# A change to a kernel

A Trainium2 kernel in Tile. Each change is traced through the code before it is run; then its result is given, and at the end why.

## The inputs

From the reference program:

~~~python
D_MODEL = 1024
BATCH = 1
SEQ = 1024
DEPTH = 1
DEC_BATCH = 1
DEC_SEQ = 1024
PAST_LEN = 128
N_META = 16
GRID_W = 64
HEAD_DIM = 64
N_Q_HEADS = 8
N_KV_HEADS = 2
ATTN_WIDTH = N_Q_HEADS * HEAD_DIM
KV_WIDTH = N_KV_HEADS * HEAD_DIM
LRU_WIDTH = D_MODEL - ATTN_WIDTH
LRU_BLOCKS = 8
LRU_BLOCK_W = LRU_WIDTH // LRU_BLOCKS
IN_WIDTH = ATTN_WIDTH + 2 * KV_WIDTH + 2 * LRU_WIDTH
CONV_W = 4
CONV_LEFT = 2
LRU_C = 8.0
ROPE_AXIS_DIM = HEAD_DIM // 2
ROPE_THETA = 10000.0
Q_BLOCK = 128
FFN_HIDDEN = -(-8 * D_MODEL // (3 * 256)) * 256
EPS = 1e-6
kernel_name = "hymba_griffin_axial_gqa_encoder"
_drawn_inputs = setup_inputs
def setup_inputs(seed: int = 0) -> dict:
    key = jax.random.key(seed)
    ks = jax.random.split(key, 24)
    f32 = jnp.float32
    nrm = lambda k, shape, scale: scale * jax.random.normal(k, shape, f32)
    gain = lambda k, shape: 1.0 + 0.02 * jax.random.normal(k, shape, f32)
    u = jax.random.uniform(ks[14], (DEPTH, 2, LRU_WIDTH), f32, minval=0.9, maxval=0.999)
    s = u ** (1.0 / LRU_C)
    lru_lam = jnp.log(s) - jnp.log1p(-s)
    return {
        "x_prompt": jax.random.normal(ks[0], (BATCH, SEQ, D_MODEL), f32),
        "x_sample": jax.random.normal(ks[1], (DEC_BATCH, DEC_SEQ, D_MODEL), f32),
        "meta_tokens": nrm(ks[2], (N_META, D_MODEL), 1.0),
        "norm_mix_g": gain(ks[3], (DEPTH, D_MODEL)),
        "w_in": nrm(ks[4], (DEPTH, D_MODEL, IN_WIDTH), D_MODEL ** -0.5),
        "q_norm_g": gain(ks[5], (DEPTH, HEAD_DIM)),
        "k_norm_g": gain(ks[6], (DEPTH, HEAD_DIM)),
        "conv_w": nrm(ks[7], (DEPTH, CONV_W, LRU_WIDTH), CONV_W ** -0.5),
        "conv_b": nrm(ks[8], (DEPTH, LRU_WIDTH), 0.01),
        "lru_w_a": nrm(ks[9], (DEPTH, 2, LRU_BLOCKS, LRU_BLOCK_W, LRU_BLOCK_W), LRU_BLOCK_W ** -0.5),
        "lru_b_a": nrm(ks[10], (DEPTH, 2, LRU_WIDTH), 0.01),
        "lru_w_x": nrm(ks[11], (DEPTH, 2, LRU_BLOCKS, LRU_BLOCK_W, LRU_BLOCK_W), LRU_BLOCK_W ** -0.5),
        "lru_b_x": nrm(ks[12], (DEPTH, 2, LRU_WIDTH), 0.01),
        "lru_lam": lru_lam,
        "attn_out_g": gain(ks[15], (DEPTH, ATTN_WIDTH)),
        "lru_out_g": gain(ks[16], (DEPTH, LRU_WIDTH)),
        "w_out": nrm(ks[17], (DEPTH, D_MODEL, D_MODEL), D_MODEL ** -0.5),
        "norm_ffn_g": gain(ks[18], (DEPTH, D_MODEL)),
        "w_gate_up": nrm(ks[19], (DEPTH, D_MODEL, 2 * FFN_HIDDEN), D_MODEL ** -0.5),
        "w_down": nrm(ks[20], (DEPTH, FFN_HIDDEN, D_MODEL), FFN_HIDDEN ** -0.5),
        "final_norm_g": gain(ks[21], (D_MODEL,)),
    }
def setup_inputs(seed=0):
    import zlib
    import numpy as np
    out = dict(_drawn_inputs(seed))
    spreads = {}
    factors = {'q_norm_g': 4.66,
     'k_norm_g': 4.675,
     'lru_b_a': 21.95,
     'lru_b_x': 8.0,
     'attn_out_g': 14.993,
     'lru_out_g': 15.025,
     'norm_ffn_g': 5.18,
     'final_norm_g': 7.489}
    for name, (base, spread) in spreads.items():
        noise = np.random.default_rng([zlib.crc32(name.encode()), seed]).standard_normal(out[name].shape)
        drawn = base * np.exp(spread * noise) if base else spread * noise
        out[name] = __import__('jax').numpy.asarray(drawn.astype(out[name].dtype))
    for name, factor in factors.items():
        out[name] = (out[name] * factor).astype(out[name].dtype)
    return out
~~~

## The kernel

This version passes the check below. Parts that the changes do not touch are left out, as marked.

~~~python
import itertools
from contextlib import ExitStack
import concourse.bass as bass
import concourse.tile as tile
from concourse import mybir
from concourse._compat import with_exitstack
from concourse.masks import make_identity
F32 = mybir.dt.float32
F32R = mybir.dt.float32r
AF = mybir.ActivationFunctionType
ALU = mybir.AluOpType
AX = mybir.AxisListType
PSUM = bass.MemoryType.PSUM
P = 128
D = 1024
KD = D // P
NT = 1024
TT = NT // P
NM = 16
L = NT + NM
HD = 64
NH = 8
NKV = 2
LW = 512
CT = LW // P
# ... lines 26 to 39 left out
class Engine:
# ... lines 41 to 48 left out
    def __init__(self, eng, kind, plan):
        self.eng, self.kind, self.plan, self.free, self.sqrt = eng, kind, plan, 0.0, False
        self.cold, self.win, self.busy = True, 0, 0.0
    def clock(self, start, cost):
        while start >= (self.win + 1) * self.WINDOW:
# ... lines 54 to 59 left out
    def __getattr__(self, op):
        fn = getattr(self.eng, op)
        def emit(*args, **kw):
# ... lines 63 to 68 left out
            ins = [a for a in aps if not any(a is o for o in aps[:1])]
# ... lines 70 to 101 left out
class Plan:
    LEAD = 0.3
    def __init__(self):
        self.now = self.end = self.dma = 0.0
        self.depth = 0
        self.tasks = []
        self.tiles = {}
        self.slots = {}
        self.last = {}
        self.bufs = {"rope_sm": 1, "_sm_": 4, "_ps_d_": 3}
    @staticmethod
    def key(ap):
        dims = list(ap.ap)
        lo = ap.offset % dims[0][0] if dims[0][0] else ap.offset
        hi = lo + 1
        for st, n in dims[1:]:
            if st > 0:
                hi += st * (n - 1)
            else:
                lo += st * (n - 1)
        p0 = ap.offset // dims[0][0] if dims[0][0] else 0
        st, n = dims[1] if len(dims) > 2 else (0, 1)
        w = hi - lo - st * (n - 1)
        if not (w < st and n > 1):
            st, n, w = 0, 1, hi - lo
        return ap.tensor, (lo, hi, p0, p0 + dims[0][1], st, n, w)
# ... lines 128 to 135 left out
    def slot_free(self, tile):
        names = self.slots.get(tile.cap_key, ())
        n = next((n for tag, n in self.bufs.items() if tag in str(tile.cap_key)), 1)
        return self.last[names[-n]] if len(names) >= n else 0.0
    def ready(self, ins, outs):
        t = 0.0
        for aps, k in ((ins, 0), (outs, 1)):
            for ap in aps:
# ... lines 144 to 147 left out
                if d is None:
# ... lines 149 to 151 left out
                for other, v in d.items():
# ... lines 153 to 155 left out
    def done(self, ins, outs, end):
        self.end = max(self.end, end)
        for aps, k in ((ins, 1), (outs, 0)):
            for ap in aps:
# ... lines 160 to 162 left out
                if tile.name not in self.tiles:
                    self.slots.setdefault(tile.cap_key, []).append(tile.name)
# ... lines 165 to 167 left out
    def pace(self, start):
        while True:
# ... lines 170 to 174 left out
    def spawn(self, g, wait=0.0):
        self.tasks.append([self.now + wait, g])
        return g
    def tick(self, us=0.0):
        self.now += us
        for e in list(self.tasks):
            if e[0] <= self.now + 1e-6:
                end, self.end = self.end, 0.0
                self.depth += 1
                try:
                    wait = next(e[1])
                    e[0] = max(self.now + 0.05, self.end - self.LEAD) if wait is None else self.now + wait
# ... lines 187 to 190 left out
    def live(self, *gs):
        return any(e[1] is g for e in self.tasks for g in gs)
# ... lines 193 to 195 left out
    def wait_for(self, cond):
        while not cond():
            self.idle()
    def finish(self, *gs):
        self.wait_for(lambda: not self.live(*gs))
    def drain(self):
        while self.tasks:
            self.finish(*[e[1] for e in self.tasks])
@with_exitstack
def hymba_kernel(ctx, tc, ins, outs, dbg=None):
# ... lines 206 to 210 left out
    spawn, tick, live, wait_for, finish, drain = (
        plan.spawn, plan.tick, plan.live, plan.wait_for, plan.finish, plan.drain)
    sb = ctx.enter_context(tc.tile_pool(name="sb", bufs=1))
    ctx.enter_context(tc.manual_schedule())
    def slot(tag, shape, dt=F32, name=None):
        return sb.tile(shape, dt, tag=tag, name=name or tag)
    def fv(ap):
        return ap.bitcast(F32)
    def dump(name, ap):
        if dbg is not None and name in dbg:
# ... lines 221 to 227 left out
    sm = ctx.enter_context(tc.tile_pool(name="sm", bufs=4))
# ... lines 229 to 231 left out
    meta_lru = sb.tile([P, CT, NM], F32, name="meta_lru")
    convw = sb.tile([P, CT, 4], F32, name="convw")
    convb = sb.tile([P, CT], F32, name="convb")
    hb_a = sb.tile([P, 2, CT], F32, name="hb_a")
    hb_x = sb.tile([P, 2, CT], F32, name="hb_x")
    c2 = sb.tile([P, 2, CT], F32, name="c2")
    c2n = sb.tile([P, 2, CT], F32, name="c2n")
    c2d = sb.tile([P, 2, CT], F32, name="c2d")
    g_att = sb.tile([P, CT], F32, name="g_att")
    g_lru = sb.tile([P, CT], F32, name="g_lru")
# ... lines 242 to 285 left out
                    sync.dma_start(out=dst[:, d, :], in_=ins[nm][0, d].rearrange("(c p) -> p c", p=P))
        yield 42.0
        dve.tensor_scalar(hb_a, hb_a, 0.5, None, ALU.mult)
        dve.tensor_scalar(hb_x, hb_x, 0.5, None, ALU.mult)
        w = lambda i: arena[:, 264 + 8 * i:272 + 8 * i].rearrange("p (d c) -> p d c", d=2)
        ab, e, t, t2, acc, mx = (w(i) for i in range(6))
        dve.scalar_tensor_tensor(ab, lam, -1.0, lam, ALU.mult, ALU.max)
        act.activation(e, ab, AF.Exp, scale=-1.0)
        dve.tensor_scalar(t, e, 2.0, None, ALU.add)
        dve.reciprocal(t, t)
        dve.tensor_tensor(t, t, e, ALU.mult)
        dve.tensor_tensor(t2, t, t, ALU.mult)
        dve.memset(acc, 1.0 / 19.0)
        for k in range(8, -1, -1):
            dve.tensor_tensor(acc, acc, t2, ALU.mult)
            dve.tensor_scalar(acc, acc, 1.0 / (2 * k + 1), None, ALU.add)
            yield 0.6
        dve.tensor_tensor(acc, acc, t, ALU.mult)
        dve.tensor_scalar(mx, lam, -1.0, 0.0, ALU.mult, ALU.max)
        dve.scalar_tensor_tensor(acc, acc, 2.0, mx, ALU.mult, ALU.add)
        dve.tensor_scalar(c2, acc, -0.5 * LRU_C, None, ALU.mult)
        dve.tensor_scalar(c2n, acc, 0.5 * LRU_C, None, ALU.mult)
        dve.tensor_scalar(c2d, acc, -1.0 * LRU_C, None, ALU.mult)
    def rstd(src_ss, n, width, cols=1):
        ms = sm.tile([P, cols], F32, tag=f"ms{cols}", name="ms")
        pool.tensor_scalar(ms[:n], src_ss, 1.0 / width, EPS, ALU.mult, ALU.add)
        r = sm.tile([P, cols], F32, tag=f"rs{cols}", name="rs")
        pool.tensor_tensor(r[:n], ms[:n], negh[:n, :cols], ALU.pow)
        return r
    class WStream:
        def __init__(self, items, lo_eng, hi_dve=False):
            self.hi_dve = hi_dve
            self.items = items
            self.n_load = 0
            self.n_split = 0
            self.raw = {}
            self.out = {}
            self.lo_eng = lo_eng
        def load(self):
            i = self.n_load
            if i >= len(self.items):
                return
            self.n_load += 1
            raw = slot(f"wr{i % 2}", [P, 4, 256], name="wraw")
            for dst, src in self.items[i]:
                sync.dma_start(out=raw[:, :, dst], in_=src)
            self.raw[i] = raw
        def split(self, hi=None, lo=None):
            i = self.n_split
            if i >= len(self.items):
                return
            self.n_split += 1
            raw = self.raw.pop(i)
            hi = slot(f"wh{i % 2}", [P, 4, 256], F32R, name="whi") if hi is None else hi
            lo = slot(f"wl{i % 2}", [P, 4, 256], F32R, name="wlo") if lo is None else lo
            if self.hi_dve and 4 <= i < 10:
                dve.tensor_copy(hi, raw)
            else:
                act.copy(hi, raw)
            self.lo_eng(i).tensor_tensor(lo, raw, fv(hi), ALU.subtract)
            self.out[i] = (hi, lo)
        def prime(self, n_split=1):
            self.load()
            self.load()
            for _ in range(n_split):
                self.split()
        def take(self, i, ahead=True):
            if ahead:
                while self.n_split < min(i + 2, len(self.items)):
                    self.split()
                    self.load()
            return self.out.pop(i)
    def wcols(w, kh, c0, n):
        return w[kh * 512:(kh + 1) * 512, c0:c0 + n].rearrange("(k p) c -> p k c", p=P)
    def mm3(out, lh, ll, rh, rl, first, last):
        pe.matmul(out, lhsT=lh, rhs=rh, start=first, stop=False)
        pe.matmul(out, lhsT=lh, rhs=rl, start=False, stop=False)
        pe.matmul(out, lhsT=ll, rhs=rh, start=False, stop=last)
    def chain(*gs):
        for g in gs:
            yield from g
    S_Q = [f"s{i}" for i in range(4)]
    S_Z = [f"s{i}" for i in range(4, 8)]
    S_K, S_C, S_CH, S_CL, S_XIN, S_GW, S_GR = (f"s{i}" for i in range(10, 17))
    w_in = ins["w_in"][0]
# ... lines 371 to 373 left out
        act.activation(dst[:n], src[:n], AF.Square, accum_out=ss[:n])
        yield
        r = rstd(ss[:n], n, D)
        yield
        dve.scalar_tensor_tensor(dst[:n], src[:n], r[:n], g_b[:n], ALU.mult, ALU.mult)
    def trans_half(mk, xn, xs, c0, n, hf):
        tp = mk([P, 4, P], "tp")
        for i in range(4):
            k = hf * 4 + i
            pe.transpose(tp[:, i, :n], xn[:n, k * P:(k + 1) * P], idf[:n, :n])
        hi, lo = xs[hf][:, :, c0:c0 + n], xs[2 + hf][:, :, c0:c0 + n]
        act.copy(hi, tp[:, :, :n])
        dve.tensor_tensor(lo, tp[:, :, :n], fv(hi), ALU.subtract)
    class Trunk:
        pass
    def p1_begin(T, b):
        T.x = ins["x"][b]
        kv = [[(slice(0, 256), wcols(w_in, kh, 512, 256))] for kh in range(2)]
        items = []
        for ct in range(CT):
            for kh in range(2):
                items.append([
                    (slice(0, 128), wcols(w_in, kh, 768 + ct * P, P)),
                    (slice(128, 256), wcols(w_in, kh, 1280 + ct * P, P)),
                ])
        items[2 * b:2 * b] = kv
        for c0 in (0, 256):
            for kh in range(2):
                items.append([(slice(0, 256), wcols(w_in, kh, c0, 256))])
        T.ws = WStream(items, lambda i: pool if i >= (4 if b else 2) else dve, True)
        T.xa, T.xb = (("XH0", "XL0"), ("XH1", "XL1"))[::1 if b == 0 else -1]
        T.xs = [None] * 4
        T.g = sm.tile([P, D], F32, tag="rope", name="gmix", bufs=1)
        T.xt = {}
        T.xn = {}
    def xs_alloc(T, hf):
        for i, tag in enumerate((T.xa, T.xb)[hf]):
            T.xs[hf + 2 * i] = slot(tag, [P, 4, L], F32R, name="xs" + tag)
    XT_TAGS, XN_TAGS = [S_CH, S_CL] + S_Q[0:2], [S_XIN, S_GW] + S_Q[2:4]
    def xload(T, t):
        T.xt[t] = slot(XT_TAGS[t % 4], [P, D], name="xt")
        sync.dma_start(out=T.xt[t], in_=T.x[t * P:(t + 1) * P, :])
    def xnorm(T, t):
        T.xn[t] = slot(XN_TAGS[t % 4], [P, D], name="xn")
        yield from norm_task(T.xt.pop(t), T.xn[t], T.g, P)
        if t + 4 < TT:
            xload(T, t + 4)
    def xload_all(T, ts):
        for t in ts:
            if t in (4, 5):
                if t == 4:
                    T.xv = slot("V", [P, 2, D], name="xv")
                T.xn[t] = T.xv[:, t - 4]
            else:
                T.xn[t] = slot((S_CH, S_CL, "s2", "s3", None, None, S_XIN, S_GW)[t], [P, D], name="xn")
            sync.dma_start(out=T.xn[t], in_=T.x[t * P:(t + 1) * P, :])
    def xnorm_all(T, ts, mk):
        for t in ts:
            ss = sm.tile([P, 2], F32, tag="ssf", name="ssx")
# ... lines 433 to 442 left out
    def xtrans_all(T, hf, ts, mk, gap):
        for t in ts:
            while t not in T.xdone:
# ... lines 446 to 448 left out
    def p1(T, b):
        T.st = ExitStack()
# ... lines 451 to 453 left out
        T.tset, T.ti = (0, 1, 2), 0
# ... lines 455 to 462 left out
        def next_t():
            t = last_t.get(T.tset[(T.ti + 1) % len(T.tset)])
            return 0.0 if t is None else plan.last.get(t.name, 0.0) - plan.now
        T.bank, T.bank_t = bank, bank_t
        ws, xs = T.ws, T.xs
# ... lines 468 to 472 left out
        def norm_rope(ps, dst, C, S, nt, H, tmp, prev, done):
            n = nt * H * HD
            while live(*prev):
# ... lines 476 to 490 left out
            done.append(1)
            while b == 0 and not T.rope_k:
# ... lines 493 to 510 left out
            done.append(2)
# ... lines 512 to 521 left out
        def q_rope(qc, t, tmp):
            dst = qtok[t // 2][:, :, qc * 256:qc * 256 + 256]
            yield from norm_rope(dst, dst, ropeC["q"][:, t:t + 2, :], ropeS["q"][:, t:t + 2, :], 2, 4,
                                 tmp, [], r_done[(qc, t)])
        def q_ropes():
            while (0, 0) not in r_done or b == 0 and live(rp):
                yield
            yield from q_rope(0, 0, rope_tmp(lambda: slot(S_GR, [P, D], name="ropet")))
            while live(*lru_tasks):
                yield
            for qc, t, j in ((1, 0, 0), (0, 2, 6), (1, 2, 13), (0, 4, 20), (1, 4, 27), (0, 6, 35), (1, 6, 43)):
                while (qc, t) not in r_done or T.n_sub < j:
                    yield
                yield from q_rope(qc, t, rope_tmp(lambda: sm.tile([P, D], F32, tag="rope", name="ropet", bufs=1)))
        def kv_post(ps, t, nt, tmp, prev):
# ... lines 537 to 540 left out
            yield from norm_rope(ps[:, :, 0:128], ktok[:, t:t + nt, :], ropeC["k"][:, t:t + nt, :],
# ... lines 542 to 564 left out
        def tok_half(ps, c0, n, wh, wl, hf, first, last):
            for k in range(4):
                xh, xl = xk(hf * 4 + k)
                mm3(ps, xh[:, c0:c0 + n], xl[:, c0:c0 + n], wh[:, k, :], wl[:, k, :],
                    first and k == 0, last and k == 3)
        def q_mm(qc, wbase, order, ready):
            banks = []
            for kh in range(2):
                wh, wl = ws.take(wbase + kh)
                for t in range(TT):
                    i = t // 2
                    if kh == 0 and t % 2 == 0:
                        ready(order[i])
                        banks.append(bank(order[i], [P, 2, 256], "qp"))
                    tok_half(banks[i][:, t % 2, :], NM + t * P, P, wh, wl, kh,
                             kh == 0 and t % 2 == 0, kh == 1 and t % 2 == 1)
                    if t % 2 == 1 and kh == 1:
                        if not qtok:
                            wait_for(lambda: CT - 1 in live_g)
                            qtok.extend(slot(S_Q[i], [P, 2, 512], name=f"qtok{i}") for i in range(4))
                        spawn(q_post(banks[i], t - 1, qc))
# ... lines 586 to 589 left out
        NB_ = L + NT
# ... lines 591 to 593 left out
        def xin_of(ct):
            if ct == len(xins) and ct < 2:
                xin = slot(("s0", S_XIN)[ct], [P, L + 4], name="xin")
                pool.memset(xin[:, 0:2], 0.0)
                pool.memset(xin[:, L + 2:L + 3], 0.0)
                xins.append(xin)
                css.append(slot(("s1", S_C)[ct], [P, L], name="c"))
            return xins[ct % 2]
        def lru_buffers():
            arena = B_["arena"] = slot("H", [P, 8192], name="arena")
            B_["la"], B_["lv"], B_["lw"] = (arena[:, i * NB_:(i + 1) * NB_] for i in range(3))
            more = slot("s2", [P, 2, 512], name="ltr")
# ... lines 606 to 612 left out
        def gw_load(ct):
            for e in range(2):
                for i, nm in enumerate(("lru_w_a", "lru_w_x")):
# ... lines 616 to 618 left out
        def gate_task(ct, d, c0, c1):
            arena, la, lv, lw, ltr, ch, cl, gwt = (B_[k] for k in ("arena", "la", "lv", "lw", "ltr", "ch", "cl", "gwt"))
            n = c1 - c0
            o = c0 if d == 0 else NT + c0
            if n == NM:
                tr = arena[:, 8192 - NM:]
            else:
                tr = ltr[cnt[0] % (5 if ct < CT - 1 else 3)]
                cnt[0] += 1
            a, v, w_ = la[:, o:o + n], lv[:, o:o + n], lw[:, o:o + n]
            for i, (dst, hb) in enumerate(((tr, hb_a), (v, hb_x))):
                while next_t() > 0.1:
# ... lines 631 to 653 left out
        def lru_task(ct):
            while b == 0 and live(lr):
                yield
            live_c[ct] = spawn(conv_task(ct))
            while live(live_c[ct]) or T.n_g < ct:
                yield
            if ct == 0:
                while T.n_mm < 1 or b == 1 and live(T.after):
# ... lines 662 to 669 left out
            if ct + 1 < CT:
# ... lines 671 to 675 left out
            for i, (d, c0, c1) in enumerate([(0, 0, NM), (0, NM, NM + 512), (0, NM + 512, L),
                                             (1, NM + 512, L), (1, NM, NM + 512)]):
                if ct and i == 0:
                    while ct - 1 not in live_f or live(live_f[ct - 1]):
                        yield
                if ct and i == 3:
                    while ct - 1 not in live_r or live(live_r[ct - 1]):
                        yield
                while ct == CT - 1 and i > 3 and live(live_g[ct][i - 3]):
                    yield
                live_g[ct].append(spawn(gate_task(ct, d, c0, c1)))
                if i:
                    yield
            while live(*live_g[ct]):
# ... lines 690 to 695 left out
            while ct == 0 and (T.n_kv == 0 or live(*r0_tasks)):
                yield
            rec = sm.tile([P, NT], F32, tag="rope", name="rec", bufs=1)
            mul = pool if ct < CT - 1 else dve
# ... lines 700 to 705 left out
            def rev():
# ... lines 707 to 712 left out
                (pool if ct < CT - 1 else dve).tensor_tensor(rec, rec, lv[:, sr], ALU.add)
            live_f[ct] = spawn(fwd())
            live_r[ct] = spawn(rev())
            yield
            while live(live_f[ct], live_r[ct], *live_z[ct]):
# ... lines 718 to 732 left out
        T.n_g = T.n_mm = T.n_kv = 0
        class LruMM:
            def __init__(self, ct, w):
                self.ct, self.w = ct, w
                self.o = {}
            def cols(self, ai):
                return lin_chunks[ai] if ai < NPIN else (NM + 512 * (ai - NPIN), NM + 512 * (ai - NPIN + 1))
            def piece(self, ai, kh, evac=True):
# ... lines 741 to 745 left out
                wh, wl = self.w[kh]
                ws_ = slice(0, P) if lin else slice(P, 2 * P)
                for k in range(4):
                    xh, xl = xk(kh * 4 + k)
                    mm3(o, wh[:, k, ws_], wl[:, k, ws_], xh[:, c0:c1], xl[:, c0:c1], kh == 0 and k == 0, kh == 1 and k == 3)
# ... lines 751 to 755 left out
            def evac(self, ai):
# ... lines 757 to 761 left out
                if lin:
# ... lines 763 to 769 left out
                    if c1 == L:
                        lru_tasks.append(spawn(lru_task(ct)))
                else:
                    if ct not in z:
                        finish(*r0_tasks)
                        z[ct] = slot(S_Z[ct], [P, NT], name=f"z{ct}")
                    live_z.setdefault(ct, []).append(spawn(gelu_task(ct, o, c0 - NM)))
# ... lines 777 to 779 left out
            def rest(self, pins=range(NPIN)):
                for ais in (pins, range(NPIN, NPIN + 2)):
                    for kh in range(2):
                        for ai in ais:
                            self.piece(ai, kh)
                        if kh == 0 and ais is not pins:
                            ws.split()
                            ws.load()
                ws.split()
                ws.load()
                T.n_mm = self.ct + 1
        first = ws.take(0, False), ws.take(1, False)
        def xm_task():
# ... lines 793 to 795 left out
            yield from norm_task(xm, xmn, T.g, NM)
# ... lines 797 to 799 left out
        def split_task(bufs):
            for hi, lo in bufs:
                ws.split(hi, lo)
                ws.load()
                yield
        def kv_mm(t, tag, w, tmp):
# ... lines 806 to 810 left out
            r_tasks.append(spawn(kv_post(kp, t, 1, lambda n: (tmp[:, 0], tmp[:, 1]), [])))
        if b == 0:
# ... lines 813 to 817 left out
            xm = spawn(xm_task(), 9.0)
            early = spawn(split_task(second), 12.0)
            setup = slot(S_Z[3], [P, 1024], name="setup")
            rp, lr = spawn(setup_rope(T, setup)), spawn(setup_lru(setup), 20.0)
            nx = T.nx
            for t in range(TT + 1):
                if t + 2 < TT:
                    nx.append(spawn(xnorm(T, t + 2)))
# ... lines 826 to 844 left out
            mm0.both(2)
            for ai in range(NPIN):
                mm0.evac(ai)
            mp = bank("t0", [NM, 256], "mp")
            for kh in range(2):
                tok_half(mp, 0, NM, *first[kh], kh, kh == 0, kh == 1)
            r_tasks.append(spawn(kv_meta_post(mp)))
        else:
            second = [tuple(slot(tag, [P, 4, 256], F32R, name="wkv") for tag in tags)
                      for tags in (("s6", "s7"), ("s3", "s5"))]
            early = spawn(split_task(second))
            mm0 = LruMM(0, first)
        mm0.rest(() if b == 0 else range(NPIN))
        if b == 1:
            finish(early)
            ktmp = sm.tile([P, 4, 2, P], F32, tag="rope", name="kropet", bufs=1)
            for t in range(TT):
                if t > 3:
                    finish(r_tasks[t - 4])
                for _ in kv_mm(t, ("a2", "a0", "a1", "d0")[t % 4], second, ktmp[:, t % 4]):
                    pass
        r0_tasks = list(r_tasks)
        T.n_kv = TT
        for ct in range(1, CT):
            LruMM(ct, (ws.take(2 + 2 * ct, False), ws.take(3 + 2 * ct, False))).rest()
        def z_task():
            while live(T.k_task) or not T.go:
                yield
            zw = T.zw = [slot(t, [P, CT, NT], F32R, name="zw") for t in T.xa]
            zs = T.zs = slot("wl0", [P, NT], name="zs")
            zq = slot("wh0", [P, NT], name="zq")
            for ct in range(CT):
                while live(lru_tasks[ct]):
                    yield
                act.mul(zw[0][:, ct], z[ct], g_lru[:, ct:ct + 1])
                act.activation(zs if ct == 0 else zq, z[ct], AF.Square)
                yield
                dve.scalar_tensor_tensor(zw[1][:, ct], z[ct], g_lru[:, ct:ct + 1], fv(zw[0][:, ct]),
                                         ALU.mult, ALU.subtract)
                yield
                if ct:
                    dve.tensor_tensor(zs, zs, zq, ALU.add)
                T.n_z = ct + 1
                yield
        def h_task():
            while live(T.k_task, *lru_tasks):
                yield
            T.h = slot("H", [P, TT, D], name="h")
            for t in range(TT):
                sync.dma_start(out=T.h[:, t, :], in_=T.x[t * P:(t + 1) * P, :])
        def k_prep():
            while T.n_g < CT:
                yield
            T.kh = kh_ = [slot(t, [P, L], F32R, name="kh") for t in (S_C, S_CH)]
            T.kl = kl_ = [slot(t, [P, L], F32R, name="kl") for t in (S_CL, S_GW)]
            tps = []
            for c0 in (0, 512, 1024):
                tp = bank(f"a{c0 // 512}", [P, 512], "ktp")
                tps.append(tp)
                if c0 < NT:
# ... lines 905 to 910 left out
            for i, tp in enumerate(tps):
                cc = slice(i * 512, min(i * 512 + 512, L))
                n = cc.stop - cc.start
                for v in range(NKV):
                    same = slice(v * HD, (v + 1) * HD)
                    act.copy(kh_[v][same, cc], tp[same, :n])
                    parts.append((v, same, slice((1 - v) * HD, (2 - v) * HD), cc, tp[same, :n]))
# ... lines 918 to 921 left out
        T.n_z = T.n_sub = 0
        T.go = False
        T.ropes = spawn(q_ropes())
        def ready(o):
            if o[0] == "t":
                wait_for(lambda: T.n_g == CT)
            if o[0] == "d":
                finish(*live_z[CT - 1][int(o[1]):int(o[1]) + 1])
        for _ in q_mm(0, 10, ("a0", "a1", "d0", "a2"), ready):
            pass
        T.q1 = q_mm(1, 12, ("d1", "t0", "t1", "d0"), ready)
        for kh, t in T.q1:
            if t == 0:
                T.k_task = spawn(k_prep())
                spawn(h_task())
            if t == TT - 1:
                break
        T.z_task = spawn(z_task())
        finish(T.k_task)
        st.close()
        T.r_done = r_done
        T.vst, T.qtok = vst, qtok
    def attention(T, b):
        vst, qtok, kh_, kl_ = T.vst, T.qtok, T.kh, T.kl
        bank, bank_t = T.bank, T.bank_t
        T.tset = (0, 1)
        s_st = ExitStack()
        S = s_st.enter_context(tc.tile_pool(name="ps_s", bufs=1, space=PSUM)).tile([P, 3, 512], F32, name="S")
        dve.memset(S[:, 2, 346:348], NEG)
        n_op = [0]
        def out_block(aw, wt, t, c0, n, r):
            n_op[0] += 1
            op = bank("d0" if T.n_pv == 4 * NH and n_op[0] % 2 else "d1", [P, 512], "op")[:, :n]
            cs_ = slice(c0, c0 + n)
            for ct in range(CT):
                a_h, a_l = aw(ct)
                w_h, w_l = wt(ct)
                mm3(op, a_h, a_l, w_h, w_l, ct == 0, ct == CT - 1)
                if ct < CT - 1 and (n == 512 or ct == 1):
                    yield
            dve.scalar_tensor_tensor(T.h[:, t, cs_], op, r(), T.h[:, t, cs_], ALU.mult, ALU.add)
            yield True
        wl_t = {}
        def wl_raw(ck):
            raw = slot(f"wr{ck % 2}", [P, CT, 256], name="wlraw")
# ... lines 967 to 974 stand in the diff
                pool.tensor_tensor(lo[:, ct], raw[:, ct], fv(hi[:, ct]), ALU.subtract)
# ... lines 976 to 981 stand in the diff
            for t in range(TT):
                pe.matmul(sp[:, t, :], lhsT=T.zs[:, t * P:(t + 1) * P], rhs=ones2, start=True, stop=True)
# ... lines 984 to 995 stand in the diff
                yield
                hi, lo = wl_t[ck]
                for t in range(TT):
                    yield from out_block(
                        lambda ct: (T.zw[0][:, ct, t * P:(t + 1) * P], T.zw[1][:, ct, t * P:(t + 1) * P]),
                        lambda ct: (hi[:, ct, :], lo[:, ct, :]), t, ck * 256, 256, lambda: rl[:, t:t + 1])
                    T.n_l += 1
                if ck < 2:
                    spawn(splits((ck + 2,)))
                if ck == 2:
                    T.wa_task = spawn(wa_task())
        pt_b = []
        p_tags = [S_GR, "s4", "s5", "s6"]
        pt_m = slot(S_K, [NM, 2, 2, 256], F32R, name="ptm")
        qs_t = slot(S_XIN, [P, 2, 2, 256], F32R, name="qs")
        T.n_l = T.n_wa = T.n_prep = T.n_pv = T.a_done = 0
        def wa_raw(i):
            hf, pr = divmod(i, 2)
            raw = slot(f"wr{pr}", [P, 2, 512], name="woraw")
            sync.dma_start(out=raw, in_=w_out[pr * 256:pr * 256 + 256, hf * 512:hf * 512 + 512].rearrange(
                "(k p) c -> p k c", p=P))
            return raw
        def wa_task():
            raws = [wa_raw(0), wa_raw(1)]
            for i in range(4):
                hf, pr = divmod(i, 2)
                while T.n_l < (3 * TT + 4, 4 * TT)[hf]:
                    yield
                cs = slice(hf * 512, hf * 512 + 512)
                act.copy(T.zw[0][:, 2 * pr:2 * pr + 2, cs], raws[i])
                yield
                for k, eng in enumerate((dve, pool)):
                    eng.tensor_tensor(T.zw[1][:, 2 * pr + k, cs], raws[i][:, k], fv(T.zw[0][:, 2 * pr + k, cs]), ALU.subtract)
                if i < 2:
                    raws.append(wa_raw(i + 2))
# ... lines 1031 to 1034 left out
        def qs_prep(qb, pr):
            wait_for(lambda: len(T.r_done.get((pr // 2, qb * 2), "")) > 2)
            tp = bank("t2", [P, 256], "qtp")
            for s in range(2):
                pe.transpose(tp[:, s * P:(s + 1) * P], qtok[qb][:, s, pr * P:(pr + 1) * P], idf)
# ... lines 1040 to 1042 left out
            later.append(lambda: dve.tensor_tensor(e[64:128], tp[0:64], fv(e[0:64]), ALU.subtract))
            later.append(lambda: dve.tensor_tensor(o[0:64], tp[64:128], fv(o[64:128]), ALU.subtract))
# ... lines 1045 to 1047 left out
        def scores(j):
# ... lines 1049 to 1051 left out
            for c, (k0, n) in enumerate(KC):
# ... lines 1053 to 1059 left out
        def expo(j):
            wait_for(lambda: T.n_z >= min(j, 3))
            nm = nm_t.pop(j)
# ... lines 1063 to 1068 left out
            r = sm.tile([P, 1], F32, tag="rsum", name="rsum")
            dve.reciprocal(r, ssum)
            pool.tensor_tensor(pt[:, :L], pt[:, :L], r.to_broadcast([P, L]), ALU.mult)
        def p_trans(j, part):
            u = (j // 2) % 2
            pt = p_t[j][0]
            cols = slice((j % 2) * P, (j % 2 + 1) * P)
            tp = bank_t([P, 4, P], "ptp")
            for i in range(4):
                k = part * 4 + i
                pe.transpose(tp[:, i, :], pt[:, k * P:(k + 1) * P], idf)
                plan.depth = 1
            plan.depth = 0
            ks = slice(part * 4, part * 4 + 4)
            hi, lo = pt_b[u][:, 0, ks, cols], pt_b[u][:, 1, ks, cols]
            act.copy(hi, tp)
            later.append(lambda: dve.tensor_tensor(lo, tp, fv(hi), ALU.subtract))
        def p_trans_meta(hd):
            u = hd % 2
            tp = bank("t2", [NM, 256], "ptmp")
            for s in range(2):
                pe.transpose(tp[:, s * P:(s + 1) * P], p_t.pop(2 * hd + s)[0][:, NT:L], idf)
            act.copy(pt_m[:, u, 0, :], tp)
            later.append(lambda: dve.tensor_tensor(pt_m[:, u, 1, :], tp, fv(pt_m[:, u, 0, :]), ALU.subtract))
        at_t = {}
        def pv(hd):
            qb, hh = hd // NH, hd % NH
            u = hd % 2
            v = hh // 4
            if hh == 0:
                at_t[qb] = slot(("wh0", "s0", "s1", "s2")[qb], [P, CT, 256], name="attnT")
            o = bank("d0", [P, 256], "pvo")
            for k in range(TT):
                for s in range(2):
                    pe.matmul(o, lhsT=vst[:, k, v, :], rhs=pt_b[u][:, s, k, :], start=(k == 0 and s == 0), stop=False)
                if k == 3:
                    yield
            for s in range(2):
                pe.matmul(o, lhsT=vmeta[:, v, :], rhs=pt_m[:, u, s, :], start=False, stop=(s == 1))
            keep = slice((hh % 2) * HD, (hh % 2 + 1) * HD)
            other = slice((1 - hh % 2) * HD, (2 - hh % 2) * HD)
            dst = at_t[qb][keep, hh // 2, :]
            act.copy(dst, o[other])
            dve.tensor_tensor(dst, o[keep], dst, ALU.add)
            T.n_pv = hd + 1
            yield
        a_t = {}
        def a_prep(qb):
            while T.n_l < (3 + qb % 2) * TT or T.a_done < qb - 1 or T.n_pv < qb * NH + 2:
# ... lines 1118 to 1124 stand in the diff
                act.mul(ah[:, ct], at[:, ct], g_att[:, ct:ct + 1])
                yield
                dve.scalar_tensor_tensor(al[:, ct], at[:, ct], g_att[:, ct:ct + 1], fv(ah[:, ct]), ALU.mult, ALU.subtract)
                yield
                act.activation(at[:, ct], at[:, ct], AF.Square)
                yield
                if ct:
                    pool.tensor_tensor(at[:, 0], at[:, 0], at[:, ct], ALU.add)
                T.n_prep += 1
        def out_a(qb):
            ah, al = a_t[qb]
            rs = []
            def ra(s):
                if not rs:
                    sp = bank("t2", [P, 2, 2], "spa")
                    for i in range(2):
                        pe.matmul(sp[:, i, :], lhsT=at_t[qb][:, 0, i * P:(i + 1) * P], rhs=ones2, start=True, stop=True)
                    ssa = sm.tile([P, 2], F32, tag="ssa", name="ssa")
                    dve.tensor_copy(ssa, sp[:, :, 0])
                    rs.append(rstd(ssa, P, LW, 2))
                return rs[0][:, s:s + 1]
            for hf in range(2):
                while T.n_wa < 2 * hf + 2:
                    yield False
                for s in range(2):
                    yield from out_block(
                        lambda ct: (ah[:, ct, s * P:(s + 1) * P], al[:, ct, s * P:(s + 1) * P]),
                        lambda ct: tuple(w[:, ct, hf * 512:hf * 512 + 512] for w in T.zw),
                        qb * 2 + s, hf * 512, 512, lambda: ra(s))
            T.a_done = qb + 1
        def fill():
            yield from out_l()
            for qb in range(4):
                while T.n_prep < (qb + 1) * CT:
                    yield False
                yield from out_a(qb)
        x2 = T.x2 = {}
        X2S = ["s0", "s3", S_C, "s1", S_GR, S_XIN, S_GW, "s4"]
        X2_SUB = [0, 60, NSUB, 0, NSUB + 3, NSUB, NSUB, NSUB + 3]
        X2_OUT = [2, 2, 2, 3, 3, 3, 4, 4]
        T.x2_done = set()
        T.x2_busy = False
        def x2norm(t, g2):
            while T.a_done < X2_OUT[t] or T.n_sub < X2_SUB[t] or not g2 or T.x2_busy:
# ... lines 1169 to 1171 left out
            yield from norm_task(T.h[:, t, :], x2[t], g2[0], P)
# ... lines 1173 to 1175 left out
        def x2norms():
            g2 = []
            for t in range(TT):
                spawn(x2norm(t, g2))
            while T.a_done < 1 or live(T.ropes):
# ... lines 1181 to 1184 left out
            g2.append(g)
        def ffn_start():
            while T.a_done < 3:
                yield
            T.ffn_begin()
        ffn_t = spawn(ffn_start())
        spawn(x2norms())
        for qb in range(4):
            spawn(a_prep(qb))
# ... lines 1194 to 1201 left out
        for j in range(-1, NSUB + 2):
# ... lines 1203 to 1210 left out
            if j == 1:
                assert next(T.q1, None) is None
# ... lines 1213 to 1237 left out
        xs = T.x2s = [slot(t, [P, 4, NT], F32R, name="x2" + t) for t in T.xb]
        T.x2_in = [set(), set()]
        for step in filler:
            if step is False:
# ... lines 1242 to 1249 left out
    def ffn(T, b, nxt):
# ... lines 1251 to 1257 left out
        ws = T.ws2
        x2a = [slot(t, [P, 4, NT], F32R, name="x2" + t) for t in T.xa]
# ... lines 1260 to 1271 left out
        def wd_load(t):
            raw = slot((S_CH, S_CL)[t % 2], [P, D], name="wdraw")
            sync.dma_start(out=raw, in_=ins["w_down"][0, t * P:(t + 1) * P, :])
            if t % 3 == 1:
                both = slot("V", [P, 2, D], F32R, name="wdv")
                hi, lo = both[:, 0], both[:, 1]
            else:
                a_, b_ = ("s6", "s7") if t % 3 == 0 else (S_K, S_C)
                hi = slot(a_, [P, D], F32R, name="wdh")
                lo = slot(b_, [P, D], F32R, name="wdl")
            act.copy(hi, raw)
            pool.tensor_tensor(lo, raw, fv(hi), ALU.subtract)
            wd_t[t] = (hi, lo)
        def gu(t, side=None, begin=lambda kh: None):
            accs = [mk_g([P, 512], "gu") for _ in range(4)]
            ah = slot(f"s{2 * (t % 3)}", [P, NT], F32R, name="acth")
            al = slot(f"s{2 * (t % 3) + 1}", [P, NT], F32R, name="actl")
            for kh in range(2):
                wh, wl = ws.take(2 * t + kh)
                begin(kh)
                for i in range(4):
                    w0 = (i % 2) * P
                    c0 = (i // 2) * 512
                    while side and not done[kh] >= set(range(c0 // P, c0 // P + 4)):
                        next(side)
                    for k in range(4):
                        kk = kh * 4 + k
                        mm3(accs[i], wh[:, k, w0:w0 + P], wl[:, k, w0:w0 + P],
# ... lines 1300 to 1311 left out
        def down(ts, tmps=None):
            for t in range(TT):
                for hf in range(2):
                    op = mk_d([P, 512], "dn")
                    cs_ = slice(hf * 512, hf * 512 + 512)
                    for i, ht in enumerate(ts):
                        ah, al = act_t[ht]
                        wh, wl = wd_t[ht]
                        mm3(op, ah[:, t * P:(t + 1) * P], al[:, t * P:(t + 1) * P], wh[:, cs_], wl[:, cs_],
                            i == 0, i == len(ts) - 1)
                    if tmps is None or hf == 0:
# ... lines 1323 to 1328 left out
        def final(t, junk):
            ss = sm.tile([P, 2], F32, tag="ssf", name="ssf")
            for hf in range(2):
                jk = mk_g([P, 512], "jk") if junk is None else junk[:, hf * 512:hf * 512 + 512]
# ... lines 1333 to 1349 left out
        if nxt is None:
# ... lines 1351 to 1354 left out
        def begin(kh):
            if kh == 0:
                xload_all(nxt, (0, 2, 3))
                nxt.ws.load()
                xload_all(nxt, (4, 5, 1))
                nxt.ws.load()
                nxt.xdone = set()
                nxt.nx = [spawn(xnorm_all(nxt, ts, mk_d), w) for ts, w in (((0, 3, 5), 3.5), ((2, 4, 1), 5.0))]
            else:
                nxt.ws.split()
                xs_alloc(nxt, 0)
                nxt.tr = spawn(xtrans_all(nxt, 0, (0, 2, 3, 4, 5, 1), mk_d, 0.8))
        for i, g in enumerate(groups):
            while nxt_gu <= min(NHT - 1, g[-1] + 1):
                wd_load(nxt_gu)
                if nxt is not None and nxt_gu == NHT - 1:
# ... lines 1371 to 1380 left out
        if nxt is not None:
            xload_all(nxt, (6, 7))
            nxt.ws.split()
            nxt.ws.load()
            nxt.ws.load()
            xs_alloc(nxt, 1)
            def rest():
                spawn(xnorm_all(nxt, (6, 7), mk_g), 3.0)
                while live(nxt.tr):
                    yield
                yield from xtrans_all(nxt, 1, (0, 2, 3, 4, 5, 1), mk_g, 0.8)
                for hf in range(2):
                    yield from xtrans_all(nxt, hf, (6, 7), mk_g, 0.8)
            rest_t = spawn(rest())
            for _ in down(groups[-1]):
                tick()
            finish(rest_t)
            junk = slot("s2", [P, D], name="junk")
            def finals():
                for t in range(TT):
                    yield from final(t, junk)
            nxt.after = spawn(finals(), 1.0)
        else:
            for t, hf in down(groups[-1]):
                tick()
                if hf == 1:
                    spawn(final(t, None))
            drain()
        st.close()
        T.st.close()
    def ffn_stream(T):
        wgu = ins["w_gate_up"][0]
        items = []
        for t in range(NHT):
            for kh in range(2):
                items.append([
                    (slice(0, 128), wcols(wgu, kh, t * P, P)),
                    (slice(128, 256), wcols(wgu, kh, HID + t * P, P)),
                ])
        T.ws2 = WStream(items, lambda i: pool if i % 2 else dve)
        T.ws2.load()
        T.ws2.load()
        T.ws2.split()
    trunks = [Trunk(), Trunk()]
    for T in trunks:
        T.ffn_begin = lambda T=T: ffn_stream(T)
    T = trunks[0]
    p1_begin(T, 0)
    xload(T, 0)
    sync.dma_start(out=T.g, in_=bcast_rows(ins["norm_mix_g"][0]))
    T.ws.load()
    xload(T, 1)
    T.ws.load()
    xload(T, 2)
    xload(T, 3)
    T.nx = []
    for t in range(2):
        T.nx.append(spawn(xnorm(T, t)))
        finish(T.nx[t])
        T.ws.split()
        T.ws.load()
    for b in range(2):
        p1(trunks[b], b)
        attention(trunks[b], b)
        ffn(trunks[b], b, trunks[1] if b == 0 else None)
_INS = ['meta_tokens', 'norm_mix_g', 'w_in', 'q_norm_g', 'k_norm_g', 'conv_w', 'conv_b',
        'lru_w_a', 'lru_b_a', 'lru_w_x', 'lru_b_x', 'lru_lam', 'attn_out_g', 'lru_out_g', 'w_out',
        'norm_ffn_g', 'w_gate_up', 'w_down', 'final_norm_g']
def rope_tables():
    import numpy as np
    freqs = 10000.0 ** (-np.arange(0, 32, 2, dtype=np.float64) / 32.0)
    t = np.arange(NT)
    row = (t // 64)[:, None] * freqs
    col = (t % 64)[:, None] * freqs
    c = np.concatenate([np.cos(row), np.cos(row), np.cos(col), np.cos(col)], axis=1)
    s = np.concatenate([-np.sin(row), np.sin(row), -np.sin(col), np.sin(col)], axis=1)
    return np.stack([c, s]).astype(np.float32)
def build(inputs, dbg_shapes=None):
# ... lines 1459 to 1471 left out
    outs = [nc.dram_tensor(f"out_{i}", (1, NT, D), F32, kind="ExternalOutput").ap()[0] for i in range(2)]
    dbg = {n: nc.dram_tensor(n, s, F32, kind="ExternalOutput").ap() for n, s in (dbg_shapes or {}).items()}
# ... lines 1474 to 1476 left out
def kernel(**inputs):
    from concourse.bass_utils import run_bass_kernel_spmd
# ... lines 1479 to 1481 left out
~~~

## The check

Each version is built for the chip and then run in the instruction-level simulator with its race detector on. The run must end, and the outputs must be finite and agree with the reference within bounds. A version can fail by a data race, a semaphore race, a deadlock, NaN or inf, wrong values, a read of memory that it has not written, or a refusal by the build. The simulator fills memory that was never written with NaN and refuses most reads of bytes that still belong to an earlier tile. Tile gives a tile its slot at its first write; tiles of one tag take their slots in the order in which the code first writes them, while other ready work may be reordered; a deadlock over slots is found when the kernel is built. The race detector takes semaphore waits and drains, with what follows from them, as order. Queue order serves between TensorE's matmuls and transposes, except in the row-tile case below; on another engine it does not order a compute instruction's write after an earlier compute instruction's read, whatever the distance. It also counts as data races, when nothing orders them, two engines on one PSUM bank and 32-partition quadrant, reads included; two matmuls from different row tiles of one tiling mode into one bank and quadrant; and two Pool instructions in which different Q7 cores both read or both write the same 16 partitions, the cores being counted from each operand's start partition. A wait on an engine's compute instruction covers its earlier compute instructions. Most reads of SBUF or PSUM bytes last written under another tensor's name are refused, padding included.

## Change 1, to the kernel above

~~~diff
--- before.py
+++ after.py
@@ -967,8 +967,8 @@
             sync.dma_start(out=raw, in_=w_out[LW:, ck * 256:(ck + 1) * 256].rearrange("(k p) c -> p k c", p=P))
             return raw
         def wl_split(ck, raw):
-            hi = slot(("s7", "wh1")[ck % 2], [P, CT, 256], F32R, name="wLh")
-            lo = slot(("wl0", "wl1")[ck % 2], [P, CT, 256], F32R, name="wLl")
+            hi = slot(("wh1", "s7")[ck % 2], [P, CT, 256], F32R, name="wLh")
+            lo = slot(("wl1", "wl0")[ck % 2], [P, CT, 256], F32R, name="wLl")
             act.copy(hi, raw)
             for ct in range(CT):
                 yield
@@ -976,6 +976,15 @@
             wl_t[ck] = (hi, lo)
         def out_l():
             raws = [wl_raw(0), wl_raw(1)]
+            def splits(cks):
+                for ck in cks:
+                    if ck == 1:
+                        while live(T.z_task):
+                            yield
+                    yield from wl_split(ck, raws.pop(0))
+                    if ck < 2:
+                        raws.append(wl_raw(ck + 2))
+            spawn(splits((0, 1)), 4.0)
             while live(T.z_task) or plan.ready([T.zs[:]], []) > plan.now:
                 yield
             sp = bank("d1", [P, TT, 2], "sp")
@@ -984,12 +993,6 @@
             ssl = sm.tile([P, TT], F32, tag="ssl", name="ssl")
             dve.tensor_copy(ssl, sp[:, :, 0])
             rl = rstd(ssl, P, LW, TT)
-            def splits(cks):
-                for ck in cks:
-                    yield from wl_split(ck, raws.pop(0))
-                    if ck < 2:
-                        raws.append(wl_raw(ck + 2))
-            spawn(splits((0, 1)))
             for ck in range(4):
                 while ck not in wl_t:
                     yield
@@ -1118,7 +1121,7 @@
                 yield
             at = at_t[qb]
             ah, al = a_t[qb] = tuple(slot(t, [P, CT, 256], F32R, name=t + "a")
-                                     for t in (("s7", "wl0"), ("wh1", "wl1"))[qb % 2])
+                                     for t in (("wh1", "wl1"), ("s7", "wl0"))[qb % 2])
             for ct in range(CT):
                 while T.n_pv < qb * NH + 2 * ct + 2:
                     yield
~~~

### Trace

1. The hunks in order.
 - `wl_split`: ck 0 and 2 move from s7/wl0 to wh1/wl1, and ck 1 and 3 move to s7/wl0. Shapes stay [P, CT, 256] F32R.
 - `out_l`, first part: `splits` is defined and spawned before the wait on `T.z_task`, with a 4.0 delay. ck 1 waits for `z_task`.
 - `out_l`, second part: the old definition and spawn are removed. The later `spawn(splits((ck + 2,)))` stays.
 - `a_prep`: qb 0 and 2 now take wh1/wl1, and qb 1 and 3 take s7/wl0.

2. Operands. `act.copy(hi, raw)` is SBUF to SBUF, and the Pool subtract reads `raw` and `fv(hi)` in SBUF. No PSUM is involved, and each tile is as large as before. Nothing here is illegal, and space does not grow by tag: every one of these tags already existed.

3. ck 0 issued early. Item 13 of the phase-1 stream sits in wh1/wl1 (13 % 2 = 1) and is read by `T.q1` at kh = 1. Could ck 0's first write come before those reads? `j == 1` asserts that q1 has ended, but the lines that first advance the filler are left out. This point stays open and no verdict rests on it.

4. ck 1 against `T.zs`. `zs` has tag wl0. ck 1 leaves its loop once `z_task` is not live, copies hi, yields, then writes wl0 on Pool. The `pe.matmul(sp[:, t, :], lhsT=T.zs...)` reads are written by `out_l`, which waits for the same task and also for `plan.ready([T.zs[:]], [])`. Does the code force the reads to be written first? No line does. It depends on the Activation copy and one yield lasting longer than the next filler step. This is a possible hazard, not a certain one.

5. Pairing inside `out_l`. After ck 0 has been consumed, n_l = 8 and splits(2) is spawned on wh1/wl1, whose readers are already written. After ck 1, n_l = 16 and splits(3) goes to s7/wl0 likewise. `raws` is popped in order 0, 1, 2, 3. This closes.

6. `a_prep` against `out_l`. qb 0 waits for `T.n_l >= 3 * TT` = 24, so ck 2 has finished with wh1/wl1. qb 1 waits for 32, so ck 3 has finished with s7/wl0. qb 2 needs a_done >= 1, so `out_a(0)` has read wh1/wl1. qb 3 needs a_done >= 2, so `out_a(1)` has read s7/wl0. Within attention the swap is consistent.

7. Who takes these tags next? `ffn_start` runs `while T.a_done < 3: yield`, then `T.ffn_begin()`, which is `ffn_stream`. That ends with `T.ws2.split()` at i = 0. Its slots are `f"wh{i % 2}"` = wh0 and `f"wl{i % 2}"` = wl0. wh0 held `at_t[0]`, last used by `out_a(0)`, so it is free. wl0 has to be free once a_done is 3.

8. Before the change, wl0 held al of qb 2, read last by `out_a(2)`, which sets a_done = 3; qb 3 sat in wh1/wl1. Now wl0 holds al of qb 3. `fill` requires n_prep = 16 and then runs `out_a(3)`, whose `out_block` calls read `al[:, ct, s * P:(s + 1) * P]` for hf 0, 1 and s 0, 1. All those reads come after a_done = 3.

9. Could `ffn_start` be held off until `out_a(3)` is over? It is a spawned task gated only on a_done >= 3. `out_a(3)` has four blocks, each with three yields after its inner matmul groups and one at its end, and it sets a_done = 4 only when all have been written. The tasks are polled between filler steps; the exact tick lines are left out. Nothing in the printed code gates the task on a_done = 4.

10. The cycle. The split for item 0 uses `lo_eng(0)`, which is `dve` (i % 2 = 0): `dve.tensor_tensor(lo, raw, fv(hi), ALU.subtract)` is the first write of the new wl0 tile. It waits for the release of qb 3's al, hence for every matmul of `out_a(3)`. Behind it in the Vector queue stand the `dve.scalar_tensor_tensor(T.h[...], op, ...)` evacuations. The blocks use banks d0 and d1 alternately, so block 3 or 4 needs a bank that an earlier evacuation frees. The whole kernel runs under `tc.manual_schedule()`, which makes each engine issue its instructions in the order written, so those evacuations cannot pass the blocked write. PE waits for DVE, and DVE for PE.

11. The other order: if the split is written before `a_prep(3)` first writes al, then al waits for item 0's lo. Its readers are `ws.take(0)` matmuls in `ffn`, after attention, while attention's filler waits for n_prep = 16 and `out_a(3)`. That order also forms a cycle over wl0.

12. Weighing. The wl0 collision between `ws2` item 0 and al of qb 3 arises in both orders, so it ranks above the timing-dependent hazards of steps 3 and 4. A step 4 failure would also be a slot taken while its old tile still has unwritten reads, which again can lead to a wait cycle. The forecast is a slot deadlock found when the kernel is built.

Verdict before the run: it deadlocks (chance of passing: 5 in 100).

### Result

The version deadlocked.

~~~text
DeadlockException: Deadlock detected!
Tile wraw_6096 (needed by I-6097, InstDMACopy from kernel.py::77) is waiting for a slot of tag 'wr0' of pool 'sb' (bufs=1); all of that tag's slots are held by wraw_5907.
Tile wlo_5914 (needed by I-5916, InstTensorTensor from kernel.py::100) is waiting for a slot of tag 'wl0' of pool 'sb' (bufs=1); all of that tag's slots are held by wl0a_5491.
If the tiles on a line above must be live at the same time, raise bufs= for their tag or give some of them another tag.
  line 1482, in kernel: nc, arrays = build(inputs)
  line 1477, in build: with tile.TileContext(nc) as tc:
~~~

## Why change 1 failed

Another version passed the same check. Against the failing version (the hunks that bear on the fault; 4 others are left out):

~~~diff
--- before.py
+++ after.py
@@ -313,8 +313,8 @@
         pool.tensor_tensor(r[:n], ms[:n], negh[:n, :cols], ALU.pow)
         return r
     class WStream:
-        def __init__(self, items, lo_eng, hi_dve=False):
-            self.hi_dve = hi_dve
+        def __init__(self, items, lo_eng, hi_dve=False, odd=0):
+            self.hi_dve, self.odd = hi_dve, odd
             self.items = items
             self.n_load = 0
             self.n_split = 0
@@ -336,8 +336,8 @@
                 return
             self.n_split += 1
             raw = self.raw.pop(i)
-            hi = slot(f"wh{i % 2}", [P, 4, 256], F32R, name="whi") if hi is None else hi
-            lo = slot(f"wl{i % 2}", [P, 4, 256], F32R, name="wlo") if lo is None else lo
+            hi = slot(f"wh{(i + self.odd) % 2}", [P, 4, 256], F32R, name="whi") if hi is None else hi
+            lo = slot(f"wl{(i + self.odd) % 2}", [P, 4, 256], F32R, name="wlo") if lo is None else lo
             if self.hi_dve and 4 <= i < 10:
                 dve.tensor_copy(hi, raw)
             else:
@@ -1121,7 +1121,7 @@
                 yield
             at = at_t[qb]
             ah, al = a_t[qb] = tuple(slot(t, [P, CT, 256], F32R, name=t + "a")
-                                     for t in (("wh1", "wl1"), ("s7", "wl0"))[qb % 2])
+                                     for t in ((f"wh{1 - b}", f"wl{1 - b}"), ("s7", f"wl{b}"))[qb % 2])
             for ct in range(CT):
                 while T.n_pv < qb * NH + 2 * ct + 2:
                     yield
@@ -1411,7 +1411,7 @@
             drain()
         st.close()
         T.st.close()
-    def ffn_stream(T):
+    def ffn_stream(T, b):
         wgu = ins["w_gate_up"][0]
         items = []
         for t in range(NHT):
@@ -1420,13 +1420,13 @@
                     (slice(0, 128), wcols(wgu, kh, t * P, P)),
                     (slice(128, 256), wcols(wgu, kh, HID + t * P, P)),
                 ])
-        T.ws2 = WStream(items, lambda i: pool if i % 2 else dve)
+        T.ws2 = WStream(items, lambda i: pool if i % 2 else dve, odd=1 - b)
         T.ws2.load()
         T.ws2.load()
         T.ws2.split()
     trunks = [Trunk(), Trunk()]
-    for T in trunks:
-        T.ffn_begin = lambda T=T: ffn_stream(T)
+    for b, T in enumerate(trunks):
+        T.ffn_begin = lambda T=T, b=b: ffn_stream(T, b)
     T = trunks[0]
     p1_begin(T, 0)
     xload(T, 0)
~~~

The rule is in the message: tag `'wl0'` has `bufs=1`, and its holder `wl0a_5491` must be released before `wlo_5914` can be written.

The holder comes from `a_prep`, whose changed line gives qb 1 and 3 `("s7", "wl0")`; by the code it is likely qb 3's. `ffn_start` leaves its loop at `T.a_done` 3 and calls `ffn_stream`, whose `T.ws2.split()` takes item 0 into wh0 and wl0. `out_a(3)`, which reads qb 3's `al`, is only then due. `lo_eng(0)` is `dve`, so likely I-5916 stands in the Vector queue ahead of evacuations that the remaining matmuls of `out_a(3)` need, and those matmuls must finish before wl0 is free. The `wr0` line follows: `wraw_5907` waits for its subtract, so `wraw_6096` cannot load.

In the kernel before change 1, qb 3 sat in wh1/wl1 and qb 2 in s7/wl0; qb 2's readers were all written by a_done 3.

The repair passes `odd=1 - b` to `WStream` and hands b to `ffn_stream`. For b = 0, item 0 goes to wh1/wl1, last used by qb 2, while qb 3 keeps wl0. For b = 1, item 0 goes to wh0/wl0 and `f"wl{b}"` puts qb 3 in wl1. This cures the cycle, since the new tile's earlier readers are already issued.

On a chip. The build stops while the instructions are being ordered, so no program exists and nothing reaches a chip.

The trace in hindsight. Steps 8 to 10 decided it: qb 3's `al` in wl0, the gate at a_done 3, and item 0's lo on `dve`. The count of four blocks holds (two halves by two s), as do the alternating banks: `a_prep(3)` ends only at n_pv 32, which is 4 * NH. The holder `wl0a_5491` and waiter `wlo_5914` match the order of step 10; the reverse order in step 11 was not run. Steps 3 and 9 rested partly on left-out lines. Step 4's doubt about `T.zs` is not settled by this message; the printed hunks of the passing version do not touch the early spawn of `splits`, but four hunks are left out, so its pass does not settle the doubt either. Step 12's guess about how step 4 would fail was not run.

To carry over. When a change swaps which block of a sequence uses which single-slot tag, check the last block against the next phase's first write to that tag, and whether that phase's start gate waits for the last block's readers.
